# A change to a kernel

A Trainium2 kernel in raw Bass. Each change is traced through the code before it is run; then its result is given, and at the end why.

## The inputs

From the reference program:

~~~python
D_MODEL = 1024
BATCH = 1
SEQ = 512
DEPTH = 2
GRID_W = 64
CTX_LEN = 256
EPS = 1e-6
F32 = jnp.float32
N_EVEN = (DEPTH + 1) // 2
N_ODD = DEPTH // 2
SSD_HEADS = 16
SSD_HEAD_DIM = 64
SSD_INNER = SSD_HEADS * SSD_HEAD_DIM
SSD_GROUPS = 2
SSD_R = SSD_HEADS // SSD_GROUPS
SSD_STATE = 128
SSD_BC = SSD_GROUPS * SSD_STATE
SSD_CHUNK = 128
DT_MIN = 1e-3
DT_MAX = 1e-1
MLSTM_HEADS = 4
MLSTM_QK_DIM = 128
MLSTM_V_DIM = 256
MLSTM_QK = MLSTM_HEADS * MLSTM_QK_DIM
MLSTM_INNER = MLSTM_HEADS * MLSTM_V_DIM
MLSTM_CHUNK = 128
CONV_K = 3
CONV_CH = SSD_INNER + 2 * SSD_BC + 2 * MLSTM_QK
CONV_SPLITS = (SSD_INNER, SSD_BC, SSD_BC, MLSTM_QK, MLSTM_QK)
EVEN_SPLITS = (CONV_CH, SSD_INNER, MLSTM_INNER, MLSTM_INNER, 2 * SSD_HEADS, 2 * MLSTM_HEADS, 2 * MLSTM_HEADS)
EVEN_PROJ = sum(EVEN_SPLITS)
EVEN_MIX = SSD_INNER + MLSTM_INNER
ATT_HEAD_DIM = 64
SWA_HEADS = 8
SWA_KV_HEADS = 2
DENSE_HEADS = 8
DENSE_KV_HEADS = 2
WINDOW = 128
BLOCK = 128
ROPE_THETA = 10000.0
N_GROUPS = 4
~~~

The reference program's inputs, by name, type and shape:

~~~text
x: float32 [1, 512, 1024]
c: float32 [1, 1024]
ctx: float32 [1, 256, 1024]
c_ctx: float32 [1024]
ada_w: float32 [2, 1024, 6144]
ada_b: float32 [2, 6144]
norm1_w: float32 [2, 1024]
norm2_w: float32 [2, 1024]
ev_w_in: float32 [1, 1024, 5680]
ev_conv_w: float32 [1, 3, 2560]
ev_conv_b: float32 [1, 2560]
ev_dt_bias: float32 [1, 2, 16]
ev_a_log: float32 [1, 2, 16]
ev_d_skip: float32 [1, 16]
ev_ssd_norm_w: float32 [1, 1024]
ev_ig_bias: float32 [1, 2, 4]
ev_fg_bias: float32 [1, 2, 4]
ev_mlstm_norm_w: float32 [1, 1024]
ev_w_out: float32 [1, 2048, 1024]
od_w_in: float32 [1, 1024, 1536]
od_sink: float32 [1, 8]
od_q_norm_w: float32 [1, 64]
od_k_norm_w: float32 [1, 64]
od_w_out: float32 [1, 1024, 1024]
moe_w_group: float32 [2, 1024, 4]
moe_w_expert: float32 [2, 1024, 16]
moe_w_gate: float32 [2, 4, 4, 1024, 256]
moe_w_up: float32 [2, 4, 4, 1024, 256]
moe_w_down: float32 [2, 4, 4, 256, 1024]
final_norm_w: float32 [1024]
~~~

## The kernel

This version passes the check below. Parts that the changes do not touch are left out, as marked.

~~~python
from contextlib import ExitStack
import numpy as np
import concourse.bass as bass
from concourse import mybir
from concourse.alu_op_type import AluOpType as ALU
F32 = mybir.dt.float32
BF16 = mybir.dt.bfloat16
I32 = mybir.dt.int32
ACT = mybir.ActivationFunctionType
AX = mybir.AxisListType
P = 128
D = 1024
KD = D // P
# ... lines 14 to 31 left out
def wait_alone(eng, sem, value, passed):
    eng.wait_ge(sem, value)
    eng.sem_inc(passed, 1)
# ... lines 35 to 73 left out
def phase_front(kit):
    nc, A, consts, aT = kit.nc, kit.A, kit.consts, kit.aT
    with ExitStack() as st:
        sb = lambda n, s, d=F32: st.enter_context(nc.sbuf_tensor(f"fr_{n}", s, d))
        ps = lambda n, s: st.enter_context(nc.psum_tensor(f"fr_{n}", s, F32))
# ... lines 79 to 86 left out
        S = lambda n: kit.sem("fr_" + n)
# ... lines 88 to 92 left out
        ss_ready, rs_half, rs_ready, xn_ready, x_turned, act_out, dve_out = (
            S(n) for n in ("ss_ready", "rs_half", "rs_ready", "xn_ready", "x_turned", "act_out", "dve_out"))
# ... lines 95 to 115 left out
        def _(act):
# ... lines 117 to 139 left out
            for T in range(NT):
                act.wait_ge(x_turned, T + 1)
# ... lines 142 to 149 left out
        def _(dve):
# ... lines 151 to 161 left out
            for T in range(NT):
                dve.wait_ge(x_turned, T + 1)
# ... lines 164 to 175 left out
        def _(pe):
# ... lines 177 to 181 left out
            for T in range(NT):
# ... lines 183 to 188 left out
                last.then_inc(x_turned, 1)
# ... lines 190 to 202 left out
        last = nc.tensor.matmul(out[32 * j:32 * j + 32, :], ccol[:, k, :], w[:, j * BANK:(j + 1) * BANK],
                                start=(k == 0), stop=(k == KD - 1))
# ... lines 205 to 233 left out
    kit.w_tail = scope.enter_context(kit.nc.sbuf_tensor("ie_w_tail", [P, KD, TAILW], F32))
    kit.w_conv = [scope.enter_context(kit.nc.sbuf_tensor(f"ie_w_conv{h}", [P, KD, 2 * P], F32)) for h in range(2)]
    kit.tail_clear, kit.tail_loaded = kit.sem("ie_tail_clear"), kit.sem("ie_tail_loaded")
    kit.w_loaded = [kit.sem(f"ie_w_loaded{h}") for h in range(2)]
# ... lines 238 to 245 left out
    kit.clear_first, kit.load_first = clear_first, load_first
def phase_in_even(kit):
# ... lines 248 to 262 left out
    with ExitStack() as st:
# ... lines 264 to 293 left out
        S = lambda n: kit.sem("ie_" + n)
# ... lines 295 to 307 left out
        kit.z_stored = z_stored = [S(f"z_stored{s}") for s in range(4)]
# ... lines 309 to 325 left out
        def gates(dve, V, ch):
# ... lines 327 to 333 left out
            def chunks(x):
                return x[:, :].rearrange("r (t q) -> r t q", q=P)
# ... lines 336 to 346 left out
            dve.sem_inc(act_needs, 1)
# ... lines 348 to 391 left out
            ch(TT(chunks(r["f"]), sc["tot"][:, :].unsqueeze(2).to_broadcast([NDT, NT, P]), chunks(r["ac"]), ALU.subtract))
            ch(TT(chunks(g["bf"]), gc["min"][:, :].unsqueeze(2).to_broadcast([NML, NT, P]), chunks(g["M"]), ALU.subtract))
            ch(TT(chunks(g["bb"]), chunks(g["g"]), gc["end"][:, :].unsqueeze(2).to_broadcast([NML, NT, P]), ALU.subtract))
            ch(TT(gc["end2"][:, :], gc["min"][:, :], gc["end"][:, :], ALU.subtract))
            dve.sem_inc(act_needs, 1)
# ... lines 397 to 544 left out
        def _(pool):
# ... lines 546 to 568 left out
            for s in range(4):
                pool.sem_inc(stage_free[s], 1)
            kit.retire("fr_")
            for m in range(GROUPS):
# ... lines 573 to 575 left out
                if 2 <= m < GROUPS - 2:
                    pool.wait_ge(z_stored[(m - 2) % 4], (m - 2) // 4 * 16 + 16)
                    pool.sem_inc(stage_free[(m - 2) % 4], 1)
        @block.scalar
        def _(act):
# ... lines 581 to 615 left out
            for s in range(4):
                act.sem_inc(z_taken[s], 1)
            zvo_out(act)
        @block.vector
        def _(dve):
            V = nc.vector
            ch = Chain(dve, chain_v)
            for _n in range(2):
                dve.sem_inc(u_free, 1)
                dve.sem_inc(tok_ready, 1)
# ... lines 626 to 629 left out
            def taps(p):
                h = p % 2
                for t in range(2):
# ... lines 633 to 643 left out
                    dve.sem_inc(u_free, 1)
# ... lines 645 to 690 left out
    after = kit.room5[:, 2 * (NT + 1) * D:RING * SLOT]
    kit.room, kit.beside = after[:, 0:20 * TOK], after[:, 20 * TOK:20 * TOK + 2 * BANK]
# ... lines 693 to 699 left out
    kit.rc_tiles = {n: [part(*shape) for _d in range(2)] for n, shape in (
        ("bcq", (12, P)), ("xb", (SSD_HEADS * SSD_P + SSD_GROUPS * SSD_STATE,)), ("kt", (ML_HEADS, ML_QK)), ("v1", (ML_HEADS, ML_V + 1)),
        ("mt", (SSD_HEADS, P)), ("pt", (ML_HEADS, P)), ("qw", (ML_HEADS, P)))}
    kit.rc_loaded = {n: [kit.sem(f"rc_{n}_loaded{d}") for d in range(2)] for n in kit.rc_tiles}
# ... lines 704 to 713 left out
def phase_recurrent(kit):
# ... lines 715 to 725 left out
    with ExitStack() as st:
        sb = lambda n, s: st.enter_context(nc.sbuf_tensor(f"rc_{n}", s, F32))
        two = lambda n, s: [sb(f"{n}{d}", s) for d in range(2)]
        ps = lambda n, s: st.enter_context(nc.psum_tensor(f"rc_{n}", s, F32))
# ... lines 730 to 740 left out
        S = lambda n: kit.sem("rc_" + n)
# ... lines 742 to 750 left out
        y_last, kit.wr_loaded = S("y_last"), S("wr_loaded")
        first_skip, first_gated, first_squared, first_mean, first_root = (
            S(n) for n in ("first_skip", "first_gated", "first_squared", "first_mean", "first_root"))
        kit.first_loaded = first_loaded = S("first_loaded")
# ... lines 755 to 933 left out
        def _(pe):
            MM = nc.tensor.matmul
            def scores(n):
# ... lines 937 to 941 left out
                for g in range(SSD_GROUPS):
                    MM(ps_s[:, BANK + g * P:BANK + (g + 1) * P], bcq[d][:, g, :], bcq[d][:, 2 + g, :], start=True, stop=True)
                for h in range(ML_HEADS):
                    last = MM(ps_s[:, h * P:(h + 1) * P], bcq[d][:, 8 + h, :], bcq[d][:, 4 + h, :], start=True, stop=True)
                last.then_inc(scores_ready, 1)
            def step(n):
                d = n % 2
                if n >= 2:
# ... lines 950 to 953 left out
                    for g in range(SSD_GROUPS):
                        last = MM(ps_a[:, g * BANK:(g + 1) * BANK], bcq[d][:, 2 + g, :], hst[d][:, g * QUARTER:(g + 1) * QUARTER, :], start=True, stop=True)
# ... lines 956 to 961 left out
                    for h in range(ML_HEADS):
                        MM(ps_n[:, h, 0:NV1], qw[d][:, h, :], cst[d][:, h, :], start=True, stop=False)
# ... lines 964 to 969 left out
                for h in range(ML_HEADS):
                    last = MM(ps_n[:, h, 0:NV1], pt[d][:, h, :], v1[d][:, h, :], start=(n < 2), stop=True)
# ... lines 972 to 977 left out
                for h in range(SSD_HEADS):
                    if h % QUARTER == 0:
                        pe.wait_ge(mt_ready, n * SSD_GROUPS + h // QUARTER + 1)
                    last = MM(ps_a[:, h * SSD_P:(h + 1) * SSD_P], mt[d][:, h, :], xdt[d][:, h, :], start=True, stop=True)
# ... lines 982 to 988 left out
                for g in range(SSD_GROUPS):
                    last = MM(ps_a[:, g * BANK:(g + 1) * BANK], xb[d][:, HD + g * P:HD + (g + 1) * P], xde[d][:, g * QUARTER:(g + 1) * QUARTER, :], start=True, stop=True)
# ... lines 991 to 993 left out
                for h in range(ML_HEADS):
                    last = MM(ps_n[:, h, 0:NV1], kw[d][:, h, :], v1[d][:, h, :], start=True, stop=True)
# ... lines 996 to 1099 left out
def phase_out(kit, layer, sources, w_out, K, h_out):
# ... lines 1101 to 1110 left out
    with ExitStack() as st:
        sb = lambda n, s, d=F32: st.enter_context(nc.sbuf_tensor(f"po{layer}_{n}", s, d))
        ps = lambda n, s: st.enter_context(nc.psum_tensor(f"po{layer}_{n}", s, F32))
        w = kit.room5[:, 2 * (NT + 1) * D:RING * SLOT].rearrange("p (k d) -> p k d", d=D) if even else None
        gate, sc2, sh2 = ([sb(f"{n}{s}", [P, D]) for s in range(len(sources))] for n in ("gate", "sc2", "sh2"))
# ... lines 1116 to 1137 left out
        S = lambda n: kit.sem(f"po{layer}_" + n)
# ... lines 1139 to 1146 left out
        kit.t_stored = t_stored
# ... lines 1148 to 1197 left out
        def _(pool):
# ... lines 1199 to 1201 left out
            for s, (src, tile0, n_src, cond) in enumerate(sources):
                for dst, c, sem in ((gate[s], 2, gate_loaded[s]), (sc2[s], 4, mod_loaded[s]), (sh2[s], 3, mod_loaded[s])):
# ... lines 1204 to 1240 left out
        def _(act):
            ACTV = nc.scalar.activation
            def prepare(n):
# ... lines 1244 to 1255 left out
                act.sem_inc(ss_ready, 1)
# ... lines 1257 to 1297 left out
        def _(dve):
# ... lines 1299 to 1307 left out
            def scale(n, sums):
# ... lines 1309 to 1320 left out
                dve.sem_inc(in_free, 1)
# ... lines 1322 to 1324 left out
            def gates(n, c):
# ... lines 1326 to 1332 left out
                TT(n1[:, cols], ps_y[:, cols], gate[s][:, cols], ALU.mult).then_inc(gated, 1)
# ... lines 1334 to 1351 left out
            def fold_router():
                dve.wait_ge(cols_turned, 1)
                ch(V.tensor_copy(vcol[:, :, :].rearrange("p v k -> p (v k)"), ps_r[:, 32:32 + NV * KD]))
                dve.sem_inc(cols_out, 1)
# ... lines 1356 to 1362 left out
                dve.sem_inc(part_ready, 1)
            def take_shift():
                dve.wait_ge(part_summed, 1)
                ch(V.tensor_copy(shift[:, :, :].rearrange("p s n -> p (s n)"), ps_r[:, BANK - 20 * len(sources):BANK]))
                dve.sem_inc(cols_out, 1)
# ... lines 1368 to 1372 left out
            if even:
                dve.sem_inc(mix_ready, 1)
                dve.sem_inc(in_free, 1)
# ... lines 1376 to 1504 left out
NGRP, EPG, FF = 4, 4, 256
# ... lines 1506 to 1510 left out
class Places:
    def __init__(self, tiles, fixed, strips, order, ring):
# ... lines 1513 to 1517 left out
        self.last = {q: (len(self.items) - 1 - self.items[::-1].index(q)) // LANES for q in order}
# ... lines 1519 to 1521 left out
        self.before = {q: order[i - RING] if i >= RING else None for i, q in enumerate(order)}
        self.whole = ring[len(order) % RING]
        self.times = [len([q for q in order if self.slot[q] == s]) for s in range(RING)]
# ... lines 1525 to 1558 left out
def route_stage(kit, layer, tile0, N, st, ps_one, ps_two):
# ... lines 1560 to 1583 left out
    S = lambda n: kit.sem(f"rt{layer}_" + n)
    exp_asked, exp_given, chosen, counted, spread, placed, given, listed = (
        S(n) for n in ("exp_asked", "exp_given", "chosen", "counted", "spread", "placed", "given", "listed"))
    slots_ready, named, chain_v = S("slots_ready"), S("named"), S("chain_v")
    ids0_ready, hot0_ready, first_listed, first_ready, planned, weighed = (
        S(n) for n in ("ids0_ready", "hot0_ready", "first_listed", "first_ready", "planned", "weighed"))
    kit.planned, kit.weighed = planned, weighed
# ... lines 1591 to 1646 left out
    def vector(dve):
# ... lines 1648 to 1660 left out
        dve.sem_inc(exp_asked, 1)
# ... lines 1662 to 1673 left out
        dve.sem_inc(exp_asked, 1)
# ... lines 1675 to 1686 left out
        STT(kit.slots_in[:, 0:1], first[:, 1:2], float(P), first[:, 0:1], ALU.mult, ALU.add).then_inc(first_ready, 1)
# ... lines 1688 to 1692 left out
        dve.sem_inc(named, 1)
# ... lines 1694 to 1712 left out
            ch(TT(full[a][:, :, :], full[a][:, :, :], slots[:, :, :], ALU.mult))
            ch(RED(posf[:, :, a], full[a][:, :, :], AX.X, ALU.add))
        pos = posf[:, :, :].rearrange("p n a -> p (n a)")
        ch(TT(past[:, :, :], pos.unsqueeze(2).to_broadcast([P, NQ, NE]), tab[:, R_EDGE:R_EDGE + NE].unsqueeze(1).to_broadcast([P, NQ, NE]), ALU.is_ge))
        dve.sem_inc(spread, 1)
        ch(RED(reach[:, :], past[:, :, :], AX.X, ALU.add))
        ch(STT(row[:, :], reach[:, :], -float(P), pos, ALU.mult, ALU.add))
        TT(row_hot[:, :, :], tab[:, R_ROW:R_ROW + P].unsqueeze(1).to_broadcast([P, NQ, P]), row[:, :].unsqueeze(2).to_broadcast([P, NQ, P]), ALU.is_equal).then_inc(placed, 1)
        ch(TT(cmp[:, :, :], tab[:, R_NUM:R_NUM + MAXGEN].unsqueeze(2).to_broadcast([P, MAXGEN, NEXP]),
              end[:, :].unsqueeze(1).to_broadcast([P, MAXGEN, NEXP]), ALU.is_ge))
        ch(RED(cexp[:, :], cmp[:, :, :], AX.X, ALU.add))
        ch(TS(cexp[:, :], cexp[:, :], float(NEXP - 1), None, ALU.min))
        ch(V.tensor_copy(kit.plan[:, NEXP:NEXP + MAXGEN], cexp[:, :]))
        dve.wait_ge(listed, 1)
        ch(V.tensor_copy(sums[:, :, :], ps_list[:, 0:2 * NE].rearrange("p (a c) -> p a c", a=2)))
        ch(TT(split[:, :, :], sums[:, :, 0:NCK], sums[:, :, 1:NE], ALU.subtract))
        ch(STT(split[:, 0, :], split[:, 1, :], float(P), split[:, 0, :], ALU.mult, ALU.add))
        V.tensor_copy(kit.slots_in[:, 1:NCK], split[:, 0, 1:NCK]).then_inc(slots_ready, 1)
        ch(V.tensor_copy(kit.plan[:, NEXP + MAXGEN:NEXP + MAXGEN + 1], end[:, NEXP - 1:NEXP]))
        ch(V.tensor_copy(kit.pos[:, 0:N, :], posf[:, :, :]))
        dve.sem_inc(planned, 1)
    def weigh(dve):
        V = nc.vector
        TT, TS, RED = V.tensor_tensor, V.tensor_scalar, V.tensor_reduce
        ch = kit.route_chain
        dve.wait_ge(exp_given, 2)
        ch(RED(pg[:, :, 0], ex[:, :, :], AX.X, ALU.add))
        ch(TS(m1[:, :, :], e2[:, :, :], 1.0, None, ALU.add))
        ch(TT(pg[:, :, :], pg[:, :, :], m1[:, :, :], ALU.mult))
        ch(V.reciprocal(kit.wts[:, 0:N, 0:1], pg[:, :, :]))
        TT(kit.wts[:, 0:N, 1:2], kit.wts[:, 0:N, 0:1], e2[:, :, :], ALU.mult).then_inc(weighed, 1)
    return {"sync": sync, "gpsimd": gpsimd, "scalar": scalar, "tensor": tensor, "vector": vector, "weigh": weigh}
SLOT = 3 * KD * FF
def begin_weights(kit, layer):
    A = kit.A
    GU = 2 * KD * FF
    kit.wgu = [kit.slot[s][:, 0:GU].rearrange("p (c k f) -> p c k f", c=2, k=KD) for s in range(RING)]
    kit.wd = [kit.slot[s][:, GU:GU + FF // P * D].rearrange("p (k d) -> p k d", d=D) for s in range(RING)]
    kit.wgu_loaded, kit.wd_loaded = ([kit.sem(f"ex{layer}_{n}{j}") for j in range(RING)] for n in ("wgu_loaded", "wd_loaded"))
    kit.w_views = [A[n][layer].rearrange("g e (p k) f -> (g e) p k f", p=P) for n in ("moe_w_gate", "moe_w_up", "moe_w_down")]
    def load_c(sp, e, s, c):
        sp.dma_start(kit.wgu[s][:, c, :, :], kit.w_views[c][bass.ds(e, 1)].rearrange("a p k f -> p (a k) f")).then_inc(kit.wgu_loaded[s], 16)
    def load_gu(sp, e, s):
        for c in range(2):
            load_c(sp, e, s, c)
    def load_d(sp, e, s):
        sp.dma_start(kit.wd[s][:, :, :], kit.w_views[2][bass.ds(e, 1)].rearrange("a p k f -> p (a k) f")).then_inc(kit.wd_loaded[s], 16)
    kit.load_c, kit.load_gu, kit.load_d = load_c, load_gu, load_d
def load_early(kit, sp, layer, piece):
    q, c = piece // 3, piece % 3
    if c < 2:
        kit.load_c(sp, q, PLACES[layer].slot[q], c)
    else:
        kit.load_d(sp, q, PLACES[layer].slot[q])
def begin_experts(kit, layer, scope):
    nc = kit.nc
    kit.xg = [scope.enter_context(nc.sbuf_tensor(f"ex{layer}_xg{j}", [P, D], F32)) for j in range(2)]
    kit.x_loaded = [kit.sem(f"ex{layer}_x_loaded{j}") for j in range(2)]
    def gather_pass(pool, c):
        pool.indirect_dma_start(out=kit.xg[c % 2][:, :], out_offset=None, in_=kit.t,
                                in_offset=bass.IndirectOffsetOnAxis(ap=kit.slots_in[:, c:c + 1], axis=0)).then_inc(kit.x_loaded[c % 2], 16)
    kit.gather_pass = gather_pass
def phase_experts(kit, layer, tile0, N):
    nc, A, consts = kit.nc, kit.A, kit.consts
    places = PLACES[layer]
    NP = places.passes
    WHOLE = places.whole
    WB = NP % 2
    times, slot, nth = places.times, places.slot, places.nth
    held = [len([c for c in range(NP) if c % 2 == s]) for s in range(2)]
    with ExitStack() as st:
        sb = lambda n, s, d=F32: st.enter_context(nc.sbuf_tensor(f"ex{layer}_{n}", s, d))
        ps = lambda n, s: st.enter_context(nc.psum_tensor(f"ex{layer}_{n}", s, F32))
        two = lambda n, s, d=F32: [sb(f"{n}{j}", s, d) for j in range(2)]
        wgu, wd, xg = kit.wgu, kit.wd, kit.xg
        xT, hid, hT, y = two("xT", [P, KD, P]), two("hid", [P, FF]), two("hT", [P, FF // P, P]), two("y", [P, D])
        idx, root = sb("idx", [P, 1], I32), sb("root", [P, 1])
        ps_gu = [ps(f"ps_gu{j}", [P, 2, FF]) for j in range(2)]
        ps_h, ps_x, ps_d = ps("ps_h", [P, 2, FF]), ps("ps_x", [P, KD, P]), ps("ps_d", [P, D])
        S = lambda n: kit.sem(f"ex{layer}_" + n)
# ... lines 1793 to 1799 stand in the diff
        def chunks(eng):
            eng.wait_ge(kit.planned, 1)
            return eng.value_load(kit.plan[0:1, NEXP + MAXGEN:NEXP + MAXGEN + 1], min_val=1, max_val=MAXGEN)
        @block.sync
        def _(sp):
            route["sync"](sp)
            for i, (q, part) in enumerate(places.loads):
                e = sp.value_load(kit.plan[0:1, q:q + 1], min_val=0, max_val=NEXP - 1)
                if part == 0:
                    sp.wait_ge(gu_ready, places.last[places.before[q]] + 1)
                    kit.load_gu(sp, e, slot[q])
                else:
                    sp.wait_ge(d_ready, places.last[places.before[q]] + 1)
                    kit.load_d(sp, e, slot[q])
                if i == 9:
                    if layer == 0:
                        kit.load_odd_small(sp)
                    else:
# ... lines 1818 to 1828 stand in the diff
                kit.load_odd(sp)
            else:
                kit.final["sync"](sp)
# ... lines 1832 to 1847 stand in the diff
                for t in range(NT - CT):
                    kit.gather_final(pool, t)
        @block.tensor
        def _(pe):
            MM, TR = nc.tensor.matmul, nc.tensor.transpose
            def turn_x(c, s, loaded):
                pe.wait_ge(x_loaded[s], loaded)
                for k in range(KD):
                    last = TR(ps_x[:, k, :], xg[s][:, k * P:(k + 1) * P], consts[:, 0:P])
                last.then_inc(x_turned, 1)
            def turn_pass(c):
                if c:
                    pe.wait_ge(xT_act, c)
                    if c > 1:
                        pe.wait_ge(xT_dve, c - 1)
                turn_x(c, c % 2, c // 2 * 16 + 16)
            def gate_up(c):
                s = c % 2
                pe.wait_ge(xT_act, c + 1)
                if c:
                    pe.wait_ge(xT_dve, c)
                mine = places.items[c * LANES:(c + 1) * LANES]
                for q in sorted(set(mine)):
                    if places.first[q] == c:
                        pe.wait_ge(wgu_loaded[slot[q]], 32 * nth[q])
                for k in range(KD):
                    for j, q in enumerate(mine):
                        rows = slice(j * LANE, (j + 1) * LANE)
                        last = MM(ps_gu[s][rows, :, :], xT[s][:, k, rows], wgu[slot[q]][:, :, k, :], start=(k == 0), stop=(k == KD - 1))
                last.then_inc(gu_ready, 1)
            def turn_h(c, s):
                pe.wait_ge(hid_ready, c + 1)
                for k in range(FF // P):
                    last = TR(ps_h[:, s, k * P:(k + 1) * P], hid[s][:, k * P:(k + 1) * P], consts[:, 0:P])
                last.then_inc(h_turned, 1)
            def down(c):
                s = c % 2
                mine = places.items[c * LANES:(c + 1) * LANES]
                for q in sorted(set(mine)):
                    if places.first[q] == c:
                        pe.wait_ge(wd_loaded[slot[q]], 16 * nth[q])
                pe.wait_ge(hT_ready, c + 1)
                if c:
                    if layer == 0:
                        pe.wait_ge(y_act, c)
                    pe.wait_ge(y_dve, c)
                for h in range(2):
                    for k in range(FF // P):
                        for j, q in enumerate(mine):
                            rows = slice(j * LANE, (j + 1) * LANE)
# ... lines 1898 to 1903 stand in the diff
            turn_pass(1)
# ... lines 1905 to 1924 stand in the diff
                if layer == 0:
                    pe.wait_ge(y_act, i + NP)
                pe.wait_ge(y_dve, i + NP)
                for h in range(2):
                    for k in range(FF // P):
                        last = MM(ps_d[:, h * BANK:(h + 1) * BANK], hT[WB][:, k, :], wd[WHOLE][:, k, h * BANK:(h + 1) * BANK],
                                  start=(k == 0), stop=(k == FF // P - 1))
# ... lines 1932 to 1937 stand in the diff
                act.wait_ge(x_turned, c + 1)
                half = KD if whole else KD // 2
                nc.scalar.copy(xT[s][:, 0:half, :], ps_x[:, 0:half, :]).then_inc(xT_act, 1)
            def gate(c, s):
                act.wait_ge(gu_ready, c + 1)
                nc.scalar.activation(hid[s][:, :].rearrange("p (k q) -> p k q", q=P), ps_gu[s][:, 0, :].rearrange("p (q k) -> p k q", q=P), ACT.Silu).then_inc(silu_ready, 1)
            def give(c, s, stored):
                act.wait_ge(d_ready, c + 1)
                if layer == 0:
                    if stored is not None:
                        act.wait_ge(y_stored[s], stored)
                    nc.scalar.copy(y[s][:, 0:BANK], ps_d[:, 0:BANK]).then_inc(y_act, 1)
                    act.wait_ge(y_act, c + 1)
                act.wait_ge(y_dve, c + 1)
                act.dma_start(kit.y[bass.ds(c * P, P), :], y[s][:, :]).then_inc(y_stored[s], 16)
            route["scalar"](act)
            take_x(0, 0, whole=True)
# ... lines 1955 to 1973 stand in the diff
            if layer:
                kit.final["scalar"](act)
        @block.vector
        def _(dve):
            V = nc.vector
            def take_x(c, s):
                dve.wait_ge(x_turned, c + 1)
                V.tensor_copy(xT[s][:, KD // 2:KD, :], ps_x[:, KD // 2:KD, :]).then_inc(xT_dve, 1)
            def gate(c, s):
                turned = hid[s][:, :].rearrange("p (k q) -> p k q", q=P)
                dve.wait_ge(silu_ready, c + 1)
                V.tensor_tensor(turned, turned, ps_gu[s][:, 1, :].rearrange("p (q k) -> p k q", q=P), ALU.mult).then_inc(hid_ready, 1)
            def take_h(c, s):
                dve.wait_ge(h_turned, c + 1)
                V.tensor_copy(hT[s][:, :, :], ps_h[:, s, :].rearrange("p (k q) -> p k q", q=P)).then_inc(hT_ready, 1)
            def give(c, s, stored):
                dve.wait_ge(d_ready, c + 1)
                if stored is not None:
                    dve.wait_ge(y_stored[s], stored)
                if layer == 0:
                    V.tensor_copy(y[s][:, BANK:D], ps_d[:, BANK:D]).then_inc(y_dve, 1)
                else:
                    V.tensor_tensor(y[s][:, :], ps_d[:, :], kit.fgate[:, :], ALU.mult).then_inc(y_dve, 1)
            route["vector"](dve)
            gate(0, 0)
            take_x(1, 1)
            route["weigh"](dve)
# ... lines 2001 to 2017 stand in the diff
    nc, A = kit.nc, kit.A
    sb = lambda n, s: scope.enter_context(nc.sbuf_tensor(f"fn_{n}", s, F32))
    kit.fx, kit.fgate, kit.fw = sb("x", [P, NT - CT, D]), sb("gate", [P, D]), sb("w", [P, D])
    over = kit.room5[:, 2 * SLOT:4 * SLOT].rearrange("p (a t d) -> p a t d", a=3, d=D)
    kit.fya, kit.fyb, kit.fxn = over[:, 0, :, :], over[:, 1, :, :], over[:, 2, :, :]
    kit.fx_loaded, kit.frow_loaded = kit.sem("fn_x_loaded"), kit.sem("fn_row_loaded")
    kit.fya_loaded, kit.fyb_loaded = ([kit.sem(f"fn_{n}{t}") for t in range(NT - CT)] for n in ("ya_loaded", "yb_loaded"))
    def load_first(sp):
        sp.dma_start(kit.fgate[:, :], kit.mod[0, 11 * D:12 * D].partition_broadcast(P)).then_inc(kit.frow_loaded, 16)
        sp.dma_start(kit.fw[:, :], A["final_norm_w"].partition_broadcast(P)).then_inc(kit.frow_loaded, 16)
    def load_rows(sp):
        sp.dma_start(kit.fx[:, :, :], kit.h_mid[CTX:TOK, :].rearrange("(t p) d -> p t d", p=P)).then_inc(kit.fx_loaded, 16)
    def gather_rows(pool, t):
        for a, (dst, loaded) in enumerate(((kit.fya, kit.fya_loaded), (kit.fyb, kit.fyb_loaded))):
            pool.indirect_dma_start(out=dst[:, t, :], out_offset=None, in_=kit.y,
                                    in_offset=bass.IndirectOffsetOnAxis(ap=kit.pos[:, t, a:a + 1], axis=0)).then_inc(loaded[t], 16)
    kit.load_final_row, kit.load_final, kit.gather_final = load_first, load_rows, gather_rows
def last_stage(kit, st):
    nc = kit.nc
    N = NT - CT
    x, fw = kit.fx, kit.fw
    sb = lambda n, s: st.enter_context(nc.sbuf_tensor(f"fn_{n}", s, F32))
    ya, yb, xn = kit.fya, kit.fyb, kit.fxn
    junk, ss, rs = sb("junk", [P, D]), sb("ss", [P, N]), sb("rs", [P, N])
    S = lambda n: kit.sem("fn_" + n)
    ya_loaded, yb_loaded = kit.fya_loaded, kit.fyb_loaded
    first_scaled, summed, h_ready, squared, mean_ready, rs_ready, xn_ready, stored, warm = (
        S(n) for n in ("first_scaled", "summed", "h_ready", "squared", "mean_ready", "rs_ready", "xn_ready", "stored", "warm"))
    def scalar(act):
        ACTV = nc.scalar.activation
        def scale_first(t):
            act.wait_ge(ya_loaded[t], 16)
            ACTV(ya[:, t, :], ya[:, t, :], ACT.Copy, scale=kit.wts[:, t, 0:1]).then_inc(first_scaled, 1)
        def square(t):
            act.wait_ge(h_ready, t + 1)
            if t:
                act.wait_ge(squared, t)
            ACTV(junk[:, :], x[:, t, :], ACT.Square, accum_out=ss[:, t:t + 1]).then_inc(squared, 1)
            act.wait_ge(mean_ready, 2 * t + 2)
            nc.scalar.sqrt(rs[:, t:t + 1], ss[:, t:t + 1]).then_inc(rs_ready, 1)
        nc.scalar.sqrt(junk[:, 0:1], kit.wts[:, 0, 0:1]).then_inc(warm, 1)
        act.wait_ge(warm, 1)
        scale_first(0)
        for t in range(N):
            if t + 1 < N:
                scale_first(t + 1)
            square(t)
    def vector(dve):
        V = nc.vector
        TT, TS, STT = V.tensor_tensor, V.tensor_scalar, V.scalar_tensor_tensor
        def add(t):
            dve.wait_ge(first_scaled, t + 1)
            dve.wait_ge(yb_loaded[t], 16)
            STT(ya[:, t, :], yb[:, t, :], kit.wts[:, t, 1:2], ya[:, t, :], ALU.mult, ALU.add).then_inc(summed, 1)
            dve.wait_ge(summed, t + 1)
            if t == 0:
                dve.wait_ge(kit.fx_loaded, 16)
            TT(x[:, t, :], x[:, t, :], ya[:, t, :], ALU.add).then_inc(h_ready, 1)
        def norm(t):
            dve.wait_ge(squared, t + 1)
            TS(ss[:, t:t + 1], ss[:, t:t + 1], 1.0 / D, EPS, ALU.mult, ALU.add).then_inc(mean_ready, 1)
            dve.wait_ge(mean_ready, 2 * t + 1)
            V.reciprocal(ss[:, t:t + 1], ss[:, t:t + 1]).then_inc(mean_ready, 1)
            dve.wait_ge(rs_ready, t + 1)
            STT(xn[:, t, :], x[:, t, :], rs[:, t:t + 1], fw[:, :], ALU.mult, ALU.mult).then_inc(xn_ready, 1)
        for t in range(N):
            add(t)
            if t:
                norm(t - 1)
        norm(N - 1)
    def sync(sp):
        for t in range(N):
            sp.wait_ge(xn_ready, t + 1)
            sp.dma_start(kit.out[0][t * P:(t + 1) * P, :], xn[:, t, :]).then_inc(stored, 16)
        sp.wait_ge(stored, 16 * N)
    kit.final = {"scalar": scalar, "vector": vector, "sync": sync}
HD, HEADS, KVH = 64, 8, 2
QKV = 1536
HALF_W = 768
NR = HEADS + KVH
# ... lines 2098 to 2106 left out
def begin_in_odd(kit, scope):
    nc, A = kit.nc, kit.A
    sb = lambda n, s: scope.enter_context(nc.sbuf_tensor(f"io_{n}", s, F32))
    kit.od_w = kit.room5[:, 2 * SLOT:4 * SLOT].rearrange("p (k n) -> p k n", n=QKV)
    kit.odd_slots = (2, 3)
    kit.wn_row, kit.rope = sb("wn_row", [P, 2, HD]), sb("rope", [P, NT - CT, NROPE])
    kit.cya, kit.cyb = [sb("ya0", [P, D])], [sb("yb0", [P, D])]
    kit.cx, kit.cgate = [sb(f"x{j}", [P, D]) for j in range(3)], [sb(f"gate{s}", [P, D]) for s in range(2)]
    S = lambda n: kit.sem("io_" + n)
    kit.od_loaded, kit.small_loaded, kit.gate_loaded = [S(f"od_loaded{c}") for c in range(3)], S("small_loaded"), S("gate_loaded")
    kit.cx_loaded, kit.cy_loaded = ([S(f"{n}{j}") for j in range(3)] for n in ("cx_loaded", "cy_loaded"))
# ... lines 2118 to 2134 left out
    def gather_rows(pool, n):
        for a, dst in enumerate((kit.cya, kit.cyb)):
            pool.indirect_dma_start(out=dst[n % 3][:, :], out_offset=None, in_=kit.y,
                                    in_offset=bass.IndirectOffsetOnAxis(ap=kit.pos[:, n, a:a + 1], axis=0)).then_inc(kit.cy_loaded[n % 3], 16)
    kit.load_odd_small, kit.load_odd_later, kit.gather_odd = load_small, load_later, gather_rows
    kit.load_odd = load_first
def phase_in_odd(kit):
    nc, A, consts, proj, qT, kT = kit.nc, kit.A, kit.consts, kit.proj, kit.qT, kit.kT
    w, wn_row, rope, x, gate = kit.od_w, kit.wn_row, kit.rope, kit.cx, kit.cgate
    RING = len(x)
    with ExitStack() as st:
        sb = lambda n, s, d=F32: st.enter_context(nc.sbuf_tensor(f"io_{n}", s, d))
        ps = lambda n, s: st.enter_context(nc.psum_tensor(f"io_{n}", s, F32))
# ... lines 2148 to 2163 left out
        S = lambda n: kit.sem("io_" + n)
# ... lines 2165 to 2212 left out
        def _(pe):
            MM, TR = nc.tensor.matmul, nc.tensor.transpose
            def turn_x(n):
                pe.wait_ge(xn_ready, n + 1)
                if n:
                    pe.wait_ge(act_out, n)
                    pe.wait_ge(dve_out, n)
                for k in range(KD):
                    last = TR(ps_x[:, k, :], xn[n % RING][:, k * P:(k + 1) * P], consts[:, 0:P])
                last.then_inc(turned, 1)
            def product(c, T, n):
# ... lines 2224 to 2234 left out
                for k in range(KD):
                    lhsT = aT[T % 2][:, k, :]
                    if c == KV:
                        if T < CT and k == KD // 2:
                            turn_x(T + 1)
                        last = MM(ps_kv(T)[:, :].rearrange("p (a n) -> p a n", a=2), lhsT,
                                  w[:, k, :].rearrange("p (a n) -> p a n", a=2)[:, :, 512:768], start=(k == 0), stop=(k == KD - 1))
                    else:
                        at = 0 if c == QS else HALF_W
                        last = MM(ps_w[c][:, :], lhsT, w[:, k, at:at + 512], start=(k == 0), stop=(k == KD - 1))
# ... lines 2245 to 2259 left out
            turn_x(0)
            for T in range(NT):
# ... lines 2262 to 2264 left out
                if CT <= T < NT - 1:
                    turn_x(T + 1)
# ... lines 2267 to 2272 left out
        def _(act):
# ... lines 2274 to 2290 left out
            def take_x(n):
                cond = 1 if n < CT else 0
                act.wait_ge(turned, n + 1)
                for k in range(KD // 2):
                    last = ACTV(aT[n % 2][:, k, :], ps_x[:, k, :], ACT.Identity, scale=kit.scale1[:, cond, 1, k:k + 1],
                                bias=kit.mcol[:, cond, 1, 0, k:k + 1])
                last.then_inc(act_out, 1)
            norm(0)
            scale_first(1)
            take_x(0)
            norm(1)
            for T in range(NT):
                if T < CT:
                    take_x(T + 1)
# ... lines 2305 to 2311 left out
                if CT <= T < NT - 1:
                    take_x(T + 1)
# ... lines 2314 to 2325 left out
        def _(dve):
# ... lines 2327 to 2330 left out
            def norm(n):
# ... lines 2332 to 2336 left out
                TT(ya[j][:, :], ya[j][:, :], gate[s][:, :], ALU.mult).then_inc(summed, 1)
# ... lines 2338 to 2343 left out
            def take_x(n):
                cond = 1 if n < CT else 0
                dve.wait_ge(turned, n + 1)
                for k in range(KD // 2, KD):
                    last = TS(aT[n % 2][:, k, :], ps_x[:, k, :], kit.scale1[:, cond, 1, k:k + 1],
                              kit.mcol[:, cond, 1, 0, k:k + 1], ALU.mult, ALU.add)
                last.then_inc(dve_out, 1)
# ... lines 2351 to 2392 left out
            take_x(0)
# ... lines 2394 to 2396 left out
            for T in range(NT):
                if T < CT:
                    take_x(T + 1)
                if T + 2 < NT:
                    norm(T + 2)
                if CT <= T < NT - 1:
                    take_x(T + 1)
                rotate(T)
            take_k(NT - 1)
def phase_attention(kit):
# ... lines 2407 to 2418 left out
    with ExitStack() as st:
        sb = lambda n, s, d=F32: st.enter_context(nc.sbuf_tensor(f"at_{n}", s, d))
        ps = lambda n, s: st.enter_context(nc.psum_tensor(f"at_{n}", s, F32))
# ... lines 2422 to 2431 left out
        S = lambda n: kit.sem("at_" + n)
# ... lines 2433 to 2474 left out
        def _(pe):
            MM, TR = nc.tensor.matmul, nc.tensor.transpose
# ... lines 2477 to 2484 left out
            def scores(g):
# ... lines 2486 to 2496 left out
                for a, b, key in parts:
                    for u in range(2):
                        rows = slice(u * HD, (u + 1) * HD)
                        last = MM(ps_s[u][:, a:b], qT[rows, i, kind * 4 + j, :], key[rows, :], start=True, stop=True)
# ... lines 2501 to 2510 left out
            def weigh(b, part):
# ... lines 2512 to 2519 left out
                for t in part:
                    for u in range(2):
                        at = kind * HALF_W + 640 + u * HD
                        last = MM(ps_o[u * HD:(u + 1) * HD, :], proj[:, tiles[t], at:at + HD], pT[b % 2][u][:, t, :, :].rearrange("p j q -> p (j q)"),
# ... lines 2524 to 2530 left out
            def spread_rec(b):
# ... lines 2532 to 2535 left out
                for j in range(4):
                    last = MM(bank[:, j * P:(j + 1) * P], sel[:, j, :, :].rearrange("k u x -> k (u x)"), rec_t[:, :], start=True, stop=True)
# ... lines 2538 to 2662 left out
def program(nc, A, out):
    with ExitStack() as stack:
        kit = Kit(nc, A, out, stack)
        kit.mod = kit.dram("mod", [2, DEPTH * 6 * D])
        kit.feat, kit.tokc, kit.zvo = kit.dram("feat", [NCH, P, TOK]), kit.dram("tokc", [TOK, CONV_CH]), kit.dram("zvo", [TOK, ZVO])
        kit.ac_rows, kit.M_rows, kit.w_rows = kit.dram("ac_rows", [NDT, TOK]), kit.dram("M_rows", [NML, TOK]), kit.dram("w_rows", [NML, TOK])
        kit.cd_rows, kit.sd_rows = kit.dram("cd_rows", [NDT, NT]), kit.dram("sd_rows", [NML, NT])
        kit.h_mid, kit.h_next, kit.t = (kit.dram(n, [TOK, D]) for n in ("h_mid", "h_next", "t"))
        kit.y = kit.dram("y", [MAXCH * P, D])
        kit.logits, kit.wts = kit.keep("logits", [P, NT, 20]), kit.keep("wts", [P, NT, 2])
        kit.pos, kit.plan = kit.keep("pos", [P, NT, 2], I32), kit.keep("plan", [P, NEXP + MAXGEN + 1], I32)
        kit.slots_in = kit.keep("slots_in", [P, NCK], I32)
        kit.tab, kit.strict_b, kit.ones_b = kit.keep("tab", [P, NROUTE]), kit.keep("strict_b", [P, P], BF16), kit.keep("ones_b", [P, P], BF16)
        kit.wr = kit.keep("wr", [P, KD, 20])
        kit.room5 = kit.keep("room5", [P, RING * SLOT])
        kit.slot = [kit.room5[:, s * SLOT:(s + 1) * SLOT] for s in range(RING)]
# ... lines 2679 to 2741 left out
~~~

## The check

Each version is built for the chip and then run in the instruction-level simulator with its race detector on. The run must end, and the outputs must be finite and agree with the reference within bounds. A version can fail by a data race, a semaphore race, a deadlock, NaN or inf, wrong values, a read of memory that it has not written, or a refusal by the build. The simulator fills memory that was never written with NaN and refuses most reads of bytes that still belong to an earlier tile.

## Change 1, to the kernel above

~~~diff
--- before.py
+++ after.py
@@ -1793,7 +1793,6 @@
         passed, whole_free = S("passed"), S("whole_free")
         route = route_stage(kit, layer, tile0, N, st, ps_d[:, 0:BANK], ps_d[:, BANK:D])
         wgu_loaded, wd_loaded, x_loaded, y_stored = kit.wgu_loaded, kit.wd_loaded, kit.x_loaded, [S(f"y_stored{j}") for j in range(2)]
-        all_stored = S("all_stored")
         idx_ready, gu_ready, silu_ready, hid_ready, x_turned, xT_act, xT_dve, h_turned, hT_ready, d_ready, y_act, y_dve = (
             S(n) for n in ("idx_ready", "gu_ready", "silu_ready", "hid_ready", "x_turned", "xT_act", "xT_dve", "h_turned", "hT_ready", "d_ready", "y_act", "y_dve"))
         block = st.enter_context(nc.Block())
@@ -1818,11 +1817,14 @@
                         kit.load_final(sp)
             sp.wait_ge(d_ready, places.ends[WHOLE] + 1)
             sp.sem_inc(whole_free, 1)
-            with sp.Fori(0, chunks(sp)) as i:
+            n = chunks(sp)
+            with sp.Fori(0, n) as i:
                 e = sp.value_load(kit.plan[0:1, bass.ds(i + NEXP, 1)], min_val=0, max_val=NEXP - 1)
                 sp.wait_ge(whole_free, i + 1)
                 kit.load_gu(sp, e, WHOLE)
                 kit.load_d(sp, e, WHOLE)
+            wait_alone(sp, wgu_loaded[WHOLE], n * 32 + times[WHOLE] * 32, passed)
+            sp.sem_inc(wgu_loaded[WHOLE], 32)
             if layer == 0:
                 for s in kit.odd_slots:
                     sp.wait_ge(d_ready, places.ends[s] + 1)
@@ -1832,16 +1834,18 @@
         @block.gpsimd
         def _(pool):
             route["gpsimd"](pool)
-            for c in range(2, NP):
+            for c in range(2, NP + 1):
                 pool.wait_ge(x_turned, c - 1)
                 kit.gather_pass(pool, c)
-            with pool.Fori(0, chunks(pool)) as i:
-                pool.wait_ge(x_turned, i + NP)
-                nc.gpsimd.tensor_copy(idx[:, :], kit.slots_in[:, bass.ds(i + NP, 1)]).then_inc(idx_ready, 1)
+            n = chunks(pool)
+            with pool.Fori(0, n) as i:
+                pool.wait_ge(x_turned, i + (NP + 1))
+                nc.gpsimd.tensor_copy(idx[:, :], kit.slots_in[:, bass.ds(i + (NP + 1), 1)]).then_inc(idx_ready, 1)
                 wait_alone(pool, idx_ready, i + 1, passed)
                 pool.indirect_dma_start(out=xg[WB][:, :], out_offset=None, in_=kit.t,
                                         in_offset=bass.IndirectOffsetOnAxis(ap=idx[:, 0:1], axis=0)).then_inc(x_loaded[WB], 16)
-            pool.wait_ge(all_stored, 1)
+            wait_alone(pool, y_stored[WB], n * 16 + held[WB] * 16, passed)
+            pool.wait_ge(y_stored[1 - WB], held[1 - WB] * 16)
             if layer == 0:
                 kit.gather_odd(pool, 0)
             else:
@@ -1898,6 +1902,13 @@
                             last = MM(ps_d[rows, h * BANK:(h + 1) * BANK], hT[s][:, k, rows], wd[slot[q]][:, k, h * BANK:(h + 1) * BANK],
                                       start=(k == 0), stop=(k == FF // P - 1))
                 last.then_inc(d_ready, 1)
+            def whole_gate_up(i):
+                pe.wait_ge(xT_act, i + (NP + 1))
+                pe.wait_ge(xT_dve, i + NP)
+                pe.wait_ge(wgu_loaded[WHOLE], i * 32 + (times[WHOLE] * 32 + 32))
+                for k in range(KD):
+                    last = MM(ps_gu[WB][:, :, :], xT[WB][:, k, :], wgu[WHOLE][:, :, k, :], start=(k == 0), stop=(k == KD - 1))
+                last.then_inc(gu_ready, 1)
             kit.turn_first = lambda: turn_pass(0)
             route["tensor"](pe)
             gate_up(0)
@@ -1905,20 +1916,13 @@
             for c in range(NP):
                 if c + 1 < NP:
                     gate_up(c + 1)
+                else:
+                    whole_gate_up(0)
                 turn_h(c, c % 2)
-                if c + 2 < NP:
+                if c + 2 <= NP:
                     turn_pass(c + 2)
                 down(c)
             with pe.Fori(0, chunks(pe)) as i:
-                pe.wait_ge(xT_act, i + NP)
-                pe.wait_ge(xT_dve, i + (NP - 1))
-                turn_x(None, WB, i * 16 + (held[WB] * 16 + 16))
-                pe.wait_ge(xT_act, i + (NP + 1))
-                pe.wait_ge(xT_dve, i + NP)
-                pe.wait_ge(wgu_loaded[WHOLE], i * 32 + (times[WHOLE] * 32 + 32))
-                for k in range(KD):
-                    last = MM(ps_gu[WB][:, :, :], xT[WB][:, k, :], wgu[WHOLE][:, :, k, :], start=(k == 0), stop=(k == KD - 1))
-                last.then_inc(gu_ready, 1)
                 turn_h(i + NP, WB)
                 pe.wait_ge(wd_loaded[WHOLE], i * 16 + (times[WHOLE] * 16 + 16))
                 pe.wait_ge(hT_ready, i + (NP + 1))
@@ -1932,6 +1936,10 @@
                 last.then_inc(d_ready, 1)
                 pe.wait_ge(d_ready, i + (NP + 1))
                 pe.sem_inc(whole_free, 1)
+                pe.wait_ge(xT_act, i + (NP + 1))
+                pe.wait_ge(xT_dve, i + NP)
+                turn_x(None, WB, i * 16 + (held[WB] * 16 + 32))
+                whole_gate_up(i + 1)
         @block.scalar
         def _(act):
             def take_x(c, s, whole=False):
@@ -1955,19 +1963,14 @@
             gate(0, 0)
             take_x(1, 1)
             for c in range(NP):
-                if c + 1 < NP:
-                    gate(c + 1, (c + 1) % 2)
-                if c + 2 < NP:
+                gate(c + 1, (c + 1) % 2)
+                if c + 2 <= NP:
                     take_x(c + 2, c % 2)
                 give(c, c % 2, c // 2 * 16 if c >= 2 else None)
-            n = chunks(act)
-            with act.Fori(0, n) as i:
-                take_x(i + NP, WB)
-                gate(i + NP, WB)
+            with act.Fori(0, chunks(act)) as i:
                 give(i + NP, WB, i * 16 + held[WB] * 16)
-            wait_alone(act, y_stored[WB], n * 16 + held[WB] * 16, passed)
-            act.wait_ge(y_stored[1 - WB], held[1 - WB] * 16)
-            act.sem_inc(all_stored, 1)
+                take_x(i + (NP + 1), WB)
+                gate(i + (NP + 1), WB)
             act.wait_ge(kit.weighed, 1)
             if layer == 0:
                 nc.scalar.sqrt(root[:, :], kit.wts[:, 0, 0:1])
@@ -2001,17 +2004,16 @@
             if layer:
                 dve.wait_ge(kit.frow_loaded, 32)
             for c in range(NP):
-                if c + 1 < NP:
-                    gate(c + 1, (c + 1) % 2)
+                gate(c + 1, (c + 1) % 2)
                 take_h(c, c % 2)
-                if c + 2 < NP:
+                if c + 2 <= NP:
                     take_x(c + 2, c % 2)
                 give(c, c % 2, c // 2 * 16 if c >= 2 else None)
             with dve.Fori(0, chunks(dve)) as i:
-                take_x(i + NP, WB)
-                gate(i + NP, WB)
                 take_h(i + NP, WB)
                 give(i + NP, WB, i * 16 + held[WB] * 16)
+                take_x(i + (NP + 1), WB)
+                gate(i + (NP + 1), WB)
             if layer:
                 kit.final["vector"](dve)
 def begin_final(kit, scope):
~~~

### Trace

1. Hunks in order.
   - `all_stored` goes.
   - sync: `n = chunks(sp)`, and after its loop a wait on `wgu_loaded[WHOLE]` plus `sem_inc(..., 32)`.
   - gpsimd: static gathers run to c = NP, the loop gathers column `i + (NP + 1)`, and the `y_stored` waits move here.
   - tensor: `whole_gate_up` is new. It is called as (0) in the static pass c = NP-1, and as (i+1) at the loop's end after `turn_x`. `turn_pass` extends to NP.
   - scalar and vector: gate and take_x of pass NP become static, and the loops rotate to give, take_x, gate.
   - Resources: xg, xT, hid, ps_gu[WB], ps_x, slots_in, wgu[WHOLE].

2. Does the static gather of pass NP agree with the counts? WB = NP % 2 and `held[WB]` counts c < NP of that parity, which is NP//2. `gather_pass(pool, NP)` targets `xg[WB]` after `x_turned >= NP-1`, so pass NP-2, the last reader of that buffer, has been turned. `turn_pass(NP)` waits for NP//2*16+16 = held*16+16. The loop's first gather raises it to held*16+32, and `turn_x(None, WB, i * 16 + (held[WB] * 16 + 32))` at i = 0 asks for exactly that. At i = n-1 it asks for held*16 + n*16 + 16, the total of all gathers. Nothing is missing.

3. Is `idx` rewritten under a gather? Iteration i waits `x_turned >= i+NP+1`, so pass NP+i is turned, and its gather, for i >= 1 issued in iteration i-1 from `idx`, has landed. `idx_ready` is waited on at i+1 before the new DMA. Closed.

4. Which extra column is read? At i = n-1 the gather uses column NP+n, a pass holding no work. Columns 1..NCK-1 are all written by `V.tensor_copy(kit.slots_in[:, 1:NCK], split[:, 0, 1:NCK])` for `slots_ready`, and an empty slot takes a difference of sums, which is 0 if nothing is counted there, a legal row of `kit.t`. Is NP+n below NCK? With n = MAXGEN the column is NP+MAXGEN. The definitions of NCK, MAXGEN and the passes are left out, so room for one more column at the largest n is not printed. At run time n is the actual count, possibly well below MAXGEN. This stays a risk without evidence of failure.

5. Does `whole_gate_up(0)` deadlock? PE reaches it at c = NP-1, before `down(NP-1)`, when `d_ready` can be at most NP-1. It waits for `wgu_loaded[WHOLE] >= times*32+32`, the sync loop's first load. That load follows `sp.wait_ge(d_ready, places.ends[WHOLE] + 1)`. If `ends[WHOLE]` were NP-1 this would need d_ready = NP and hang. `self.whole = ring[len(order) % RING]` is the slot that the next expert in ring order would take, so its last tenant is `order[len-RING]`. RING-1 experts follow it, each with at least one lane item. `kit.odd_slots` being (2, 3) makes RING at least 4, and the name room5 suggests 5. With five slots at least four items follow. With LANES = 4 and full passes that puts its last pass at NP-2 or earlier, if items are in order. Then ends+1 <= NP-1, which `down(NP-2)` supplies. LANES, RING and the item construction are left out, so this is probable and not proved.

6. Do the other sync loads before that loop fit? They wait on `places.last[places.before[q]] + 1`. For the last expert that is the tenant RING places earlier, the same pass as in step 5 or an earlier one. `chunks(sp)` needs `planned`, incremented in the vector route stage before any gate. No cycle there.

7. Rotation across engines for trip i.
   - PE: turn_h(NP+i), down, turn_x(NP+i+1), gate_up(NP+i+1).
   - ACT: give, take_x, gate.
   - DVE: take_h, give, take_x, gate.
   - Each engine's first wait is met by the one before it: `hid_ready` NP+1 comes from the static `gate(NP, WB)`, `h_turned` NP+1 from PE, `d_ready` NP+1 from down. PE's down needs `y_dve` at i+NP, and in layer 0 also `y_act`, given by the previous give.
   - The chain is acyclic, and all loops run n trips with one trailing take_x and gate each. Counts at the end are x_turned = NP+n+1, gu_ready = hid_ready = NP+n+1, d_ready = NP+n.

8. PSUM and SBUF reuse. ps_x for pass NP+i+1 waits `xT_act >= i+NP+1` and `xT_dve >= i+NP`. Pass 0 is taken whole by ACT, so those counts mean pass NP+i was taken. ps_gu[WB] is rewritten by `whole_gate_up(0)` after turn_h(NP-2), which waited `hid_ready` NP-1, after both readers. In the loop turn_h(NP+i) gives the same. xT[WB] is rewritten after turn_x, which PE runs behind the gate_up that read it; matmuls complete in program order per the Trainium skill's TensorE page. hid[WB] is rewritten only after a gate_up behind its turn_h. ps_h's single bank: turn_h(c+1) follows down(c), which waited `hT_ready` c+1. All ordered.

9. Weights. Load i is issued after `whole_free >= i+1`, given after down(NP+i-1) completes, so both wgu[WHOLE] and wd[WHOLE] have been read. `whole_gate_up(n)` has no load, so it waits for n*32+times*32+32. Sync first waits for n*32+times*32, the total of all DMAs, then adds 32. Can that increment satisfy an earlier wait? No: every smaller threshold is already met by completed DMAs. An increment of 32 on a DMA semaphore from a sequencer is new in the printed lines; the Trainium skill's rule (DMA by 16, compute by 1) gives no printed refusal for a sequencer increment, so a small doubt remains.

10. Trailing gate_up reads wgu[WHOLE] while pool, after `y_stored` totals, may gather into `kit.fya` and `kit.fyb` over slots 2 and 3 in layer 1. Does WHOLE lie there? In layer 0 `load_odd` fills slots 2 and 3 after waiting only on their static ends, not on the chunk loop's reads, so there WHOLE must be outside. Layer 1's ring is left out. If its WHOLE were 2 or 3 this would race; the same convention is likely.

11. `y_stored` waits on pool. The final values are n*16+held*16 for WB and held*16 for the other, the full totals, so every store has landed before `gather_odd` or `gather_final` reads `kit.y`. Dropping ACT's copy loses nothing else, since `kit.weighed` is still waited on there.

12. Forecast. Every printed count closes. The riskiest access is `whole_gate_up(0)` against the load behind `places.ends[WHOLE] + 1`, closed by the ring distance in `self.whole`. Next come the column `i + (NP + 1)` and the layer-1 overlay. A hang would come first if the distance failed, then an out-of-bounds column; neither follows from printed lines. A pass is the likelier result.

Verdict before the run: it passes the check (chance of passing: 73 in 100).

### Result

The version passed the check. It also gave the right result on a Trainium2 chip.

## Why change 1 passed

A near version failed with a semaphore race:

~~~text
SemaphoreRace: PE (I-6617) waits for semaphore $155 ex0_wgu_loaded4_147 >= 128, which can be met by SP (I-5557) (incremented it to 112), SP (I-5558) (incremented it to 128) and also by SP (I-5562) (incremented it to 160): on hardware the wait may pass after either.
~~~

From that version to this one:

~~~diff
--- before.py
+++ after.py
@@ -1818,9 +1818,11 @@
             sp.wait_ge(d_ready, places.ends[WHOLE] + 1)
             sp.sem_inc(whole_free, 1)
-            with sp.Fori(0, chunks(sp)) as i:
+            n = chunks(sp)
+            with sp.Fori(0, n) as i:
                 e = sp.value_load(kit.plan[0:1, bass.ds(i + NEXP, 1)], min_val=0, max_val=NEXP - 1)
                 sp.wait_ge(whole_free, i + 1)
                 kit.load_gu(sp, e, WHOLE)
                 kit.load_d(sp, e, WHOLE)
+            wait_alone(sp, wgu_loaded[WHOLE], n * 32 + times[WHOLE] * 32, passed)
             sp.sem_inc(wgu_loaded[WHOLE], 32)
             if layer == 0:
~~~

`whole_gate_up(i + 1)` on the last trip computes a pass that no load serves, so it needs `n*32 + times[WHOLE]*32 + 32`. That is 32 above the DMA total, and SP supplies it with `sp.sem_inc(wgu_loaded[WHOLE], 32)`.

Without a wait, that increment can land while the last `load_gu` is in flight and stand in for its 32. The near version did this. PE's wait for 128 on `ex0_wgu_loaded4_147` could be met by I-5557 and I-5558, which took it to 112 and 128, or by I-5562, which took it to 160. 160 = 128 + 32 fits the bare `sem_inc`, so I-5562 is likely that line, and 128 the DMA total.

The near diff adds only `n = chunks(sp)` and `wait_alone(sp, wgu_loaded[WHOLE], n * 32 + times[WHOLE] * 32, passed)`. SP now sees all DMAs complete before adding 32, so the PE thresholds up to 128 rest on DMAs alone. The message reports a wait that can also be met by an increment ordered neither after the wait nor after the increments that it counted; an increment ordered after either is safe. The Trainium skill's DMA page supports the chip side: only the full count means that the data landed. The early pass could feed unloaded weights to a real pass; not run on the chip.

The trace in hindsight. The forecast was right. Step 9 decided it: SP "first waits for n*32+times*32, the total of all DMAs, then adds 32". It named the exact line.

Step 9 also has a false part: "Load i is issued after whole_free >= i+1, given after down(NP+i-1) completes". For i = 0 the increment is SP's own, after `sp.wait_ge(d_ready, places.ends[WHOLE] + 1)`; the rule holds only from i = 1. Step 5 itself relied on that earlier release.

Step 5 rested on guesses (RING 5, LANES 4, item order); slot 4 in the message confirms RING of at least 5. Steps 4 and 10 rested on left-out values. The pass settles the build's acceptance of the sequencer increment, and shows no hang, bad column or layer-1 overlay fault in this run. It does not show column room for n = MAXGEN.

To carry over. When a rotated loop ends with a pass that has no load, and a hand increment supplies the missing count on a DMA semaphore, check that the incrementing engine first waits for the full DMA total, or that the increment is otherwise ordered after it or after the waits that this total must meet.
